# A change to a kernel

A Trainium2 kernel in Tile. Each change is traced through the code before it is run; then its result is given, and at the end why.

## The inputs

From the reference program:

~~~python
D_MODEL = 1024
BATCH = 1
SEQ = 1024
DEPTH = 2
N_MIXERS = 2
EXPAND = 2
D_INNER = EXPAND * D_MODEL
RMS_EPS = 1e-6
GLA_HEADS = 4
GLA_DK = D_MODEL // 2
GLA_DV = D_INNER
GLA_HEAD_K = GLA_DK // GLA_HEADS
GLA_HEAD_V = GLA_DV // GLA_HEADS
GLA_GATE_RANK = 16
GLA_GATE_NORMALIZER = 16.0
GLA_CHUNK = 64
GLA_PROJ = 2 * GLA_DK + 2 * GLA_DV + GLA_GATE_RANK
SSD_HEAD_DIM = 64
SSD_HEADS = D_INNER // SSD_HEAD_DIM
SSD_GROUPS = 8
SSD_HEADS_PER_GROUP = SSD_HEADS // SSD_GROUPS
SSD_STATE = 128
SSD_CONV = 4
SSD_CHUNK = 64
SSD_CONV_DIM = D_INNER + 2 * SSD_GROUPS * SSD_STATE
SSD_PROJ = D_INNER + SSD_CONV_DIM + SSD_HEADS
N_GLA = (DEPTH + 1) // 2
N_SSD = DEPTH // 2
kernel_name = "hybrid_gla_mamba2_interleaved"
_drawn_inputs = setup_inputs
def setup_inputs(seed: int = 0) -> dict:
    key = jax.random.key(seed)
    ks = jax.random.split(key, 17)
    f32 = jnp.float32
    def normal(k, shape, scale):
        return jax.random.normal(k, shape, f32) * scale
    x = jax.random.normal(ks[0], (BATCH, SEQ, D_MODEL), f32)
    norm_w = 1.0 + normal(ks[1], (DEPTH, D_MODEL), 0.02)
    gla_in_proj = normal(ks[2], (N_GLA, D_MODEL, GLA_PROJ), D_MODEL ** -0.5)
    gla_gate_up = normal(ks[3], (N_GLA, GLA_GATE_RANK, GLA_DK), GLA_GATE_RANK ** -0.5)
    gla_gate_bias = normal(ks[4], (N_GLA, GLA_DK), 0.1)
    gla_head_norm = 1.0 + normal(ks[5], (N_GLA, GLA_HEAD_V), 0.02)
    gla_out_proj = normal(ks[6], (N_GLA, GLA_DV, D_MODEL), GLA_DV ** -0.5)
    ssd_in_proj = normal(ks[7], (N_SSD, D_MODEL, SSD_PROJ), D_MODEL ** -0.5)
    ssd_conv_w = normal(ks[8], (N_SSD, SSD_CONV, SSD_CONV_DIM), SSD_CONV ** -0.5)
    ssd_conv_b = normal(ks[9], (N_SSD, SSD_CONV_DIM), 0.02)
    dt0 = jnp.exp(jax.random.uniform(ks[10], (N_SSD, SSD_HEADS), f32, np.log(1e-3), np.log(1e-1)))
    ssd_dt_bias = dt0 + jnp.log(-jnp.expm1(-dt0))
    ssd_a_log = jnp.log(jax.random.uniform(ks[11], (N_SSD, SSD_HEADS), f32, 1.0, 16.0))
    ssd_d = 1.0 + normal(ks[12], (N_SSD, SSD_HEADS), 0.02)
    ssd_gate_norm = 1.0 + normal(ks[13], (N_SSD, D_INNER), 0.02)
    ssd_out_proj = normal(ks[14], (N_SSD, D_INNER, D_MODEL), D_INNER ** -0.5)
    final_norm = 1.0 + normal(ks[15], (D_MODEL,), 0.02)
    return {"x": x, "norm_w": norm_w,
            "gla_in_proj": gla_in_proj, "gla_gate_up": gla_gate_up, "gla_gate_bias": gla_gate_bias,
            "gla_head_norm": gla_head_norm, "gla_out_proj": gla_out_proj,
            "ssd_in_proj": ssd_in_proj, "ssd_conv_w": ssd_conv_w, "ssd_conv_b": ssd_conv_b,
            "ssd_dt_bias": ssd_dt_bias, "ssd_a_log": ssd_a_log, "ssd_d": ssd_d,
            "ssd_gate_norm": ssd_gate_norm, "ssd_out_proj": ssd_out_proj,
            "final_norm": final_norm}
def setup_inputs(seed=0):
    import zlib
    import numpy as np
    out = dict(_drawn_inputs(seed))
    spreads = {}
    factors = {'gla_head_norm': 4.342,
     'ssd_conv_b': 2.975,
     'ssd_d': 7.284,
     'ssd_gate_norm': 4.284,
     'final_norm': 2.861}
    for name, (base, spread) in spreads.items():
        noise = np.random.default_rng([zlib.crc32(name.encode()), seed]).standard_normal(out[name].shape)
        drawn = base * np.exp(spread * noise) if base else spread * noise
        out[name] = __import__('jax').numpy.asarray(drawn.astype(out[name].dtype))
    for name, factor in factors.items():
        out[name] = (out[name] * factor).astype(out[name].dtype)
    return out
~~~

## The kernel

This version passes the check below.

~~~python
from contextlib import ExitStack
import numpy as np
import concourse.bass as bass
import concourse.tile as tile
from concourse import mybir
from concourse._compat import with_exitstack
from concourse.masks import make_identity
F32 = mybir.dt.float32
F32R = mybir.dt.float32r
U8 = mybir.dt.uint8
AF = mybir.ActivationFunctionType
ALU = mybir.AluOpType
P = 128
T = 512
NT = 2
D = 1024
KB = D // P
NC = T // P
EPS = 1e-6
NTMP = 8
LN_EXP = "natural_log_exp_and_others"
GH = 4
DI = 2048
LEVELS = (32, 16, 8, 4, 2, 1)
SG = 8
C_NORM = 0
C_FIN = C_NORM + 16
C_GB = C_FIN + 8
C_HN = C_GB + 4
C_CW = C_HN + 4
C_CB = C_CW + 128
C_GN = C_CB + 32
C_DS = C_GN + 16
C_DTB = C_DS + 16
C_AL = C_DTB + 1
N_PAR = C_AL + 1
@with_exitstack
def hybrid_kernel(ctx: ExitStack, tc: tile.TileContext, xT, w_in0, w_gk, w_up, w_out0,
                  w_in1, w_dt, w_out1, par, masks, tri, out):
    nc = tc.nc
    V, A, G, PE = nc.vector, nc.scalar, nc.gpsimd, nc.tensor
    dma = nc.sync.dma_start
    def pool(name, bufs, **k):
        return ctx.enter_context(tc.tile_pool(name=name, bufs=bufs, **k))
    cst = pool("cst", 1)
    sb = pool("sb", 1)
    psp = pool("psp", 4, space=bass.MemoryType.PSUM)
    psm = pool("psm", 4, space=bass.MemoryType.PSUM)
    dram = pool("dram", 1, space=bass.MemoryType.DRAM)
    cnt = [0]
    def tl(tag, bufs, shape=(P, T), dt=F32):
        cnt[0] += 1
        return sb.tile(list(shape), dt, name=f"{tag}_{cnt[0]}", tag=tag, bufs=bufs)
    def ps(tag):
        cnt[0] += 1
        return (psp if tag == "pp" else psm).tile([P, T], F32, name=f"{tag}_{cnt[0]}", tag=tag)
    def tmp(n=P):
        t = tl("t", NTMP)
        return t[:] if n == P else t[0:n, :]
    def c3(ap, w=P):
        return ap.rearrange("p (n w) -> p n w", w=w)
    pr = cst.tile([P, N_PAR], F32, name="pr")
    dma(pr[:], par)
    ident = cst.tile([P, P], F32, name="ident")
    make_identity(nc, ident)
    ones = cst.tile([P, P], F32, name="ones")
    G.memset(ones[:], 1.0)
    one = ones[:, 0:1]
    msk = cst.tile([P, len(LEVELS) + 1, 64], U8, name="msk")
    trim = cst.tile([P, P], F32, name="trim")
    idd = cst.tile([64, 32], F32, name="idd")
    idr = cst.tile([64, 32], F32R, name="idr")
    onr = cst.tile([P, P], F32R, name="onr")
    V.tensor_copy(onr[:], ones[:])
    ea_log = cst.tile([32, 1], F32, name="ea_log")
    halo = cst.tile([P, 32, 3], F32, name="halo")
    a64 = cst.tile([P, NC, 64], F32, name="a64")
    at = cst.tile([P, NC, P], F32, name="at")
    def late_constants():
        mskf = tmp()
        dma(mskf[:, 0:7 * 64], masks)
        dma(trim[:], tri)
        G.memset(a64[:], 0.0)
        G.memset(at[:], 0.0)
        V.tensor_copy(msk[:].rearrange("p s w -> p (s w)"), mskf[:, 0:7 * 64])
        V.tensor_tensor(idd[:], ident[0:64, 0:32], ident[0:64, 32:64], op=ALU.add)
        V.tensor_copy(idr[:], idd[:])
        A.activation(ea_log[:], pr[0:32, C_AL:C_AL + 1], AF.Exp)
    def col(c, n=P):
        return pr[0:n, c:c + 1]
    x1 = [[dram.tile([P, T], F32, name=f"x1_{k}_{t}") for t in range(NT)] for k in range(KB)]
    S_carry = [dram.tile([P, T], F32, name=f"S_{h}") for h in range(GH)]
    a_cum = [dram.tile([32, T], F32, name=f"a_cum_{t}") for t in range(NT)]
    H_carry = [dram.tile([P, 256], F32, name=f"H_{g}") for g in range(SG)]
    def xsrc(layer, k, t):
        return x1[k][t][:] if layer else xT[k, :, t * T:(t + 1) * T]
    RAWS, SPLIT = 3, 4
    units = []
    raws, parts = {}, {}
    pend = []
    pos = [0]
    END = object()
    def prefetch(i):
        for n in range(len(parts), min(len(raws), i + SPLIT)):
            w, prep = units[n][1], units[n][3:]
            hi = tl("wh", 5, dt=F32R)
            lo = tl("wl", 5, dt=F32R)
            A.copy(hi[:, 0:w], raws[n][:, 0:w])
            G.tensor_tensor(lo[:, 0:w], raws[n][:, 0:w], hi[:, 0:w].bitcast(F32), op=ALU.subtract)
            parts[n] = prep[0](hi, lo) if prep else (hi, lo)
        for n in range(len(raws), min(len(units), len(parts) + RAWS)):
            src, w = units[n][:2]
            raws[n] = tl("wraw", RAWS)
            dma(raws[n][:, 0:w], src)
    def flush():
        while pend:
            pend.pop(0)()
    def run(n, sides):
        for _ in range(n):
            i = pos[0]
            prefetch(i)
            after = list(pend)
            pend.clear()
            units[i][2](*parts[i])
            for f in after:
                f()
            pos[0] += 1
            for s in list(sides):
                s[2] += s[1]
                while s[2] >= 1 and s in sides:
                    s[2] -= 1
                    if next(s[0], END) is END:
                        sides.remove(s)
    def drain(g):
        for _ in g:
            pass
    def mm3(o, lh, ll, rh, rl, first, last):
        PE.matmul(o, lh, rh, start=first, stop=False)
        PE.matmul(o, lh, rl, start=False, stop=False)
        PE.matmul(o, ll, rh, start=False, stop=last)
    def rows_units(src, rh, rl, evac):
        box = []
        def half(hf):
            def f(wh, wl):
                if hf == 0:
                    box.append(ps("pp"))
                for k in range(4):
                    ks = slice(k * P, (k + 1) * P)
                    mm3(box[0][:], wh[:, ks], wl[:, ks], rh[4 * hf + k], rl[4 * hf + k],
                        hf == 0 and k == 0, hf == 1 and k == 3)
                if hf == 1:
                    pend.append(lambda: evac(box[0]))
            return f
        for hf in range(2):
            units.append((src[:, hf * T:(hf + 1) * T], T, half(hf)))
    def small_unit(src, m, rh, rl, evac):
        def prep(wh, wl):
            w2 = tl("w2", 1, (P, KB, 64), F32R)
            for i, w in enumerate((wh, wl)):
                V.tensor_copy(w2[:, :, i * m:(i + 1) * m], c3(w[:, 0:KB * m].bitcast(F32), m))
            return (w2,)
        def f(w2):
            o = ps("pp")
            for k in range(KB):
                PE.matmul(o[0:2 * m, :], w2[:, k, 0:2 * m], rh[k], start=(k == 0), stop=False)
                PE.matmul(o[0:2 * m, :], w2[:, k, 0:2 * m], rl[k], start=False, stop=(k == KB - 1))
            pend.append(lambda: evac(o))
        units.append((src, KB * m, f, prep))
    def rstd_steps(ssum, n, box):
        hi, lo = tl("t", NTMP, dt=F32R)[:], tl("t", NTMP, dt=F32R)[:]
        A.copy(hi, ssum)
        V.tensor_tensor(lo, ssum, hi.bitcast(F32), op=ALU.subtract)
        p = ps("mb")
        PE.matmul(p[:], onr[:], hi, start=True, stop=False)
        PE.matmul(p[:], onr[:], lo, start=False, stop=True)
        yield
        v, l = tmp(), tmp()
        V.tensor_scalar(v, p[:], 1.0 / n, EPS, op0=ALU.mult, op1=ALU.add)
        A.activation(l, v, AF.Ln)
        A.activation(l, l, AF.Exp, scale=-0.5)
        r = tl("rstd", 2)[:]
        V.tensor_tensor(v, v, l, op=ALU.mult)
        V.scalar_tensor_tensor(v, v, -0.5, l, op0=ALU.mult, op1=ALU.mult)
        V.scalar_tensor_tensor(r, v, 1.5, l, op0=ALU.add, op1=ALU.mult)
        box.append(r)
        yield
    def square_into(ss, src, first, eng):
        if first:
            A.activation(ss, src, AF.Square)
        else:
            sq = tmp()
            A.activation(sq, src, AF.Square)
            eng.tensor_tensor(ss, ss, sq, op=ALU.add)
    def loader(layer, t):
        tiles = []
        if layer == 0 and t == 0:
            return lambda k: accs[k]
        def get(k):
            while len(tiles) < min(KB, k + 3):
                tiles.append(tl("xn", 3))
                dma(tiles[-1][:], xsrc(layer, len(tiles) - 1, t))
            return tiles[k][:]
        return get
    def norm_stats(layer, t, box):
        get = loader(layer, t)
        get(0)
        ss = tl("ss", 3)[:]
        for k in range(KB):
            x = get(k)
            square_into(ss, x, k == 0, V)
            yield
        yield from rstd_steps(ss, D, box)
    def norm_apply(layer, t, box, rh, rl):
        get = loader(layer, t)
        get(0)
        r = box[0]
        for k in range(KB):
            x = get(k)
            h = tmp()
            V.scalar_tensor_tensor(h, x, col(C_NORM + layer * KB + k), r, op0=ALU.mult, op1=ALU.mult)
            a = tl(f"hh{k}", 1, dt=F32R)[:]
            b = tl(f"hl{k}", 1, dt=F32R)[:]
            A.copy(a, h)
            V.tensor_tensor(b, h, a.bitcast(F32), op=ALU.subtract)
            rh.append(a)
            rl.append(b)
            if k % 2:
                yield
    accs = {}
    def load_acc(t):
        for k in range(KB):
            accs[k] = tl(f"acc{k}", 1)[:]
            dma(accs[k], xsrc(0, k, t))
            if t:
                yield
    class Gla:
        def __init__(self, t):
            self.t = t
            self.rh, self.rl = [], []
            self.q, self.k, self.v, self.g, self.y = {}, {}, {}, {}, {}
        def gk(self):
            def evac(o):
                low = tmp(32)
                A.copy(low, o[0:32, :])
                st = tl("stp", 2, (96, T), F32R)
                V.tensor_copy(st[0:32, :], low)
                V.tensor_tensor(st[32:64, :], low, st[0:32, :].bitcast(F32), op=ALU.subtract)
                V.tensor_copy(st[64:96, :], low)
                self.low = st[:]
            small_unit(w_gk, 16, self.rh, self.rl, evac)
        def qkv(self, h):
            base = h * 10
            rh, rl = self.rh, self.rl
            def eq(o):
                self.q[h] = tl("m0", 2)[:]
                A.mul(self.q[h], o[:], 128.0 ** -0.5)
            def ek(o):
                self.k[h] = tl("m1", 2)[:]
                A.copy(self.k[h], o[:])
            rows_units(w_in0[base], rh, rl, eq)
            rows_units(w_in0[base + 1], rh, rl, ek)
            banks = []
            def vrow(kb):
                def f(wh, wl):
                    if kb == 0:
                        banks.extend(ps("pp") for _ in range(NC))
                    for c in range(NC):
                        cs = slice(c * P, (c + 1) * P)
                        o = banks[c][:]
                        PE.matmul(o, rh[kb][:, cs], wh[:], start=(kb == 0), stop=False)
                        PE.matmul(o, rh[kb][:, cs], wl[:], start=False, stop=False)
                        PE.matmul(o, rl[kb][:, cs], wh[:], start=False, stop=(kb == KB - 1))
                    if kb == KB - 1:
                        def evac():
                            self.v[h] = []
                            for c in range(NC):
                                vt = tl("v", 6)[:]
                                if c % 2:
                                    V.tensor_copy(vt, banks[c][:])
                                else:
                                    A.copy(vt, banks[c][:])
                                self.v[h].append(vt)
                        pend.append(evac)
                return f
            for kb in range(KB):
                units.append((w_in0[base + 2 + kb // 2][:, (kb % 2) * T:(kb % 2 + 1) * T], T, vrow(kb)))
        def gate(self, h):
            self.g[h] = []
            def eg(o):
                g = tl("sg", 4)[:]
                A.copy(g, o[:])
                self.g[h].append(g)
            for vb in range(4):
                rows_units(w_in0[h * 10 + 6 + vb], self.rh, self.rl, eg)
        def outp(self, h):
            t = self.t
            def unit(fb):
                def f(wh, wl):
                    yh, yl = self.y[h]
                    o = ps("pp")
                    for k in range(4):
                        ks = slice(k * P, (k + 1) * P)
                        mm3(o[:], wh[:, ks], wl[:, ks], yh[k], yl[k], k == 0, k == 3)
                    def evac():
                        V.tensor_tensor(accs[fb], o[:], accs[fb], op=ALU.add)
                        if h == GH - 1:
                            pend.append(lambda: dma(x1[fb][t][:], accs[fb]))
                    pend.append(evac)
                return f
            for fb in range(KB):
                i = (h // 2) * KB + fb
                units.append((w_out0[i][:, (h % 2) * T:(h % 2 + 1) * T], T, unit(fb)))
        def mixer(self, h):
            t = self.t
            q, k = self.q[h], self.k[h]
            wraw = tl("wupr", 1, (96, P))
            dma(wraw[:], w_up[:, h * P:(h + 1) * P])
            wup = tl("wup", 2, (96, P), F32R)
            V.tensor_copy(wup[:], wraw[:])
            V.tensor_tensor(wup[64:96, :], wraw[64:96, :], wup[64:96, :].bitcast(F32), op=ALU.subtract)
            S = None
            if t:
                S = tl("x", 4)[:]
                dma(S, S_carry[h][:])
            yield
            z = ps("mb")
            PE.matmul(z[:], wup[:], self.low, start=True, stop=True)
            yield
            m, l = tmp(), tmp()
            A.activation(l, z[:], AF.Abs, bias=col(C_GB + h))
            V.tensor_scalar(m, z[:], col(C_GB + h), 0.0, op0=ALU.add, op1=ALU.min)
            A.activation(l, l, AF.Exp, scale=-1.0)
            A.activation(l, l, AF.Ln, bias=one)
            b = tl("m2", 1)[:]
            for c in range(NC):
                cs = slice(c * P, (c + 1) * P)
                V.tensor_tensor_scan(b[:, cs], m[:, cs], l[:, cs], 0.0, op0=ALU.add, op1=ALU.subtract)
            yield
            bc = c3(b)
            dec = tl("decg", 2, (P, NC))
            A.activation(dec[:].unsqueeze(2), bc[:, :, P - 1:P], AF.Exp, scale=1.0 / 16)
            kd = tmp()
            V.tensor_tensor(c3(kd), bc[:, :, P - 1:P].to_broadcast([P, NC, P]), bc, op=ALU.subtract)
            A.activation(kd, kd, AF.Exp, scale=1.0 / 16)
            V.tensor_tensor(kd, k, kd, op=ALU.mult)
            yield
            qd = tl("x", 4)[:]
            A.activation(qd, b, AF.Exp, scale=1.0 / 16)
            V.tensor_tensor(qd, q, qd, op=ALU.mult)
            def level(s):
                w = 2 * s
                bv = c3(b, w)
                d = tmp()
                dv = c3(d, w)
                V.tensor_tensor(dv, bv, bv[:, :, s - 1:s].to_broadcast([P, T // w, w]), op=ALU.subtract)
                A.activation(dv[:, :, 0:s], dv[:, :, 0:s], AF.Exp, scale=-1.0 / 16)
                A.activation(dv[:, :, s:w], dv[:, :, s:w], AF.Exp, scale=1.0 / 16)
                V.tensor_tensor(dv[:, :, 0:s], c3(k, w)[:, :, 0:s], dv[:, :, 0:s], op=ALU.mult)
                V.tensor_tensor(dv[:, :, s:w], c3(q, w)[:, :, s:w], dv[:, :, s:w], op=ALU.mult)
                return d
            lv64 = level(64)
            yield
            ptk = ps("mb")
            for c in range(NC):
                cs = slice(c * P, (c + 1) * P)
                PE.transpose(ptk[:, cs], kd[:, cs], ident[:])
            p64 = ps("mb")
            for c in range(NC):
                PE.matmul(p64[0:64, c * 64:(c + 1) * 64], lv64[:, c * P:c * P + 64],
                          lv64[:, c * P + 64:(c + 1) * P], start=True, stop=True)
            lev = [level(LEVELS[0])]
            yield
            ktok = tl("ktok", 1)[:]
            A.copy(ktok, ptk[:])
            A.copy(at[0:64, :, 64:P], c3(p64[0:64, 0:NC * 64], 64))
            lev.append(level(LEVELS[1]))
            yield
            sets = list(LEVELS) + [0]
            for i in range(0, len(sets), 2):
                pg = ps("mb")
                two = sets[i:i + 2]
                for slot, s in enumerate(two):
                    lt, rt = (lev[i + slot],) * 2 if s else (k, q)
                    for c in range(NC):
                        for hh in range(2):
                            cs = slice(c * P + hh * 64, c * P + hh * 64 + 64)
                            PE.matmul(pg[hh * 64:hh * 64 + 64, slot * 256 + c * 64:slot * 256 + (c + 1) * 64],
                                      lt[:, cs], rt[:, cs], start=True, stop=True)
                for s in sets[i + 2:i + 4]:
                    if s:
                        lev.append(level(s))
                yield
                for slot in range(len(two)):
                    V.copy_predicated(
                        a64[:], msk[:, i + slot, :].unsqueeze(1).to_broadcast([P, NC, 64]),
                        c3(pg[:, slot * 256:(slot + 1) * 256], 64))
                if i + 2 < len(sets):
                    yield
            A.copy(at[0:64, :, 0:64], a64[0:64, :, :])
            A.copy(at[64:P, :, 64:P], a64[64:P, :, :])
            yield
            v = self.v[h]
            o = tl("o", 1, (P, 2, NC, 256))
            o = o[:].rearrange("p a c w -> p (a c w)").rearrange("p (b w) -> p b w", b=4)
            nst = NC - 1 if t == NT - 1 else NC
            def state(c):
                if c < nst:
                    p = ps("mb")
                    PE.matmul(p[:], ktok[:, c * P:(c + 1) * P], v[c], start=True, stop=True)
                    return p
            pst = state(0)
            yield
            for c in range(NC):
                cs = slice(c * P, (c + 1) * P)
                po = ps("mb")
                for vb in range(4):
                    vs = slice(vb * P, (vb + 1) * P)
                    if S is not None:
                        PE.matmul(po[:, vs], S[:, vs], qd[:, cs], start=True, stop=False)
                    PE.matmul(po[:, vs], v[c][:, vs], at[:, c, :], start=(S is None), stop=True)
                if c < nst:
                    Sn = tl("x", 4)[:]
                    if S is None:
                        V.tensor_copy(Sn, pst[:])
                    else:
                        V.scalar_tensor_tensor(Sn, S, dec[:, c:c + 1], pst[:], op0=ALU.mult, op1=ALU.add)
                    S = Sn
                    if c == NC - 1:
                        dma(S_carry[h][:], S)
                pst = state(c + 1)
                yield
                A.copy(o[:, :, cs], c3(po[:]))
            yield
            ss = tl("ss", 3)[:]
            for vb in range(4):
                square_into(ss, o[:, vb, :], vb == 0, G)
                if vb % 2:
                    yield
            yield
            box = []
            yield from rstd_steps(ss, 512, box)
            for g in self.g[h]:
                A.activation(g, g, AF.Silu)
            A.preload_act_table_set(LN_EXP)
            yh, yl = [], []
            self.y[h] = yh, yl
            for vb in range(4):
                u = tmp()
                V.scalar_tensor_tensor(u, o[:, vb, :], col(C_HN + vb), box[0], op0=ALU.mult, op1=ALU.mult)
                G.tensor_tensor(u, u, self.g[h][vb], op=ALU.mult)
                yield
                a = tl("yh", 6, dt=F32R)[:]
                c = tl("yl", 6, dt=F32R)[:]
                A.copy(a, u)
                V.tensor_tensor(c, u, a.bitcast(F32), op=ALU.subtract)
                yh.append(a)
                yl.append(c)
    class Ssd:
        def __init__(self, t):
            self.t = t
            self.rh, self.rl = [], []
            self.b, self.c, self.x, self.z, self.y, self.r = {}, {}, {}, {}, {}, []
        def dt(self):
            def evac(o):
                self.s1 = tmp(64)
                A.copy(self.s1, o[0:64, :])
            small_unit(w_dt, 32, self.rh, self.rl, evac)
        def steps(self):
            self.gss = tl("ss", 3)[:]
            yield
            yield
            px = ps("mb")
            PE.matmul(px[0:32, :], idd[:], self.s1, start=True, stop=True)
            yield
            bias = col(C_DTB, 32)
            m, e, u, l = (tmp(32) for _ in range(4))
            A.activation(e, px[0:32, :], AF.Abs, bias=bias)
            V.tensor_scalar(m, px[0:32, :], bias, 0.0, op0=ALU.add, op1=ALU.max)
            A.activation(e, e, AF.Exp, scale=-1.0)
            yield
            V.tensor_scalar(u, e, 1.0, None, op0=ALU.add)
            A.activation(l, u, AF.Ln)
            V.scalar_tensor_tensor(u, u, -1.0, e, op0=ALU.add, op1=ALU.subtract)
            A.activation(e, l, AF.Exp, scale=-1.0)
            yield
            V.tensor_tensor(u, u, e, op=ALU.mult)
            V.tensor_tensor(l, l, u, op=ALU.subtract)
            dt = m
            V.tensor_tensor(dt, l, m, op=ALU.add)
            ac, wd = e, u
            V.tensor_scalar(l, dt, ea_log[:], -1.0, op0=ALU.mult, op1=ALU.mult)
            for c in range(NC):
                cs = slice(c * P, (c + 1) * P)
                V.tensor_tensor_scan(ac[:, cs], ones[0:32, 0:1].to_broadcast([32, P]), l[:, cs], 0.0,
                                     op0=ALU.mult, op1=ALU.add)
            dma(a_cum[self.t][:], ac)
            acs = tl("stp", 2, (96, T), F32R)[0:64, :]
            self.acs = acs
            V.tensor_copy(acs[0:32, :], ac)
            V.tensor_tensor(acs[32:64, :], ac, acs[0:32, :].bitcast(F32), op=ALU.subtract)
            V.tensor_tensor(c3(wd), c3(ac)[:, :, P - 1:P].to_broadcast([32, NC, P]), c3(ac), op=ALU.subtract)
            A.activation(wd, wd, AF.Exp)
            yield
            V.tensor_tensor(wd, wd, dt, op=ALU.mult)
            ex = tl("dcx", 1, (64, 32, NC), F32R)
            V.tensor_tensor(ex[:], idd[:].unsqueeze(2).to_broadcast([64, 32, NC]),
                            c3(acs.bitcast(F32))[:, :, P - 1].unsqueeze(1).to_broadcast([64, 32, NC]),
                            op=ALU.mult)
            yield
            pt = ps("mb")
            for c in range(NC):
                cs = slice(c * P, (c + 1) * P)
                for j, src in enumerate((ac, dt, wd)):
                    o = (c * 3 + j) * 32
                    PE.transpose(pt[:, o:o + 32], src[:, cs], ident[0:32, 0:32])
            pd = ps("mb")
            PE.matmul(pd[:, 0:32 * NC], onr[0:64, :], ex[:].rearrange("p h c -> p (h c)"), start=True, stop=True)
            yield
            tok = tl("tok", 2, (P, NC, 3, 32))
            V.tensor_copy(tok[:].rearrange("p c j h -> p (c j h)"), pt[:, 0:NC * 96])
            self.tok = tok
            self.dec = tl("dec", 2, (P, 32, NC))
            A.activation(self.dec[:].rearrange("p h c -> p (h c)"), pd[:, 0:32 * NC], AF.Exp)
        def conv(self, si, o, dst):
            t = self.t
            raw = tl("raw", 2, (P, T + 3))
            if t == 0:
                G.memset(raw[:, 0:3], 0.0)
            else:
                G.tensor_copy(raw[:, 0:3], halo[:, si, :])
            A.copy(raw[:, 3:], o[:])
            A.activation(dst, o[:], AF.Identity, bias=col(C_CB + si), scale=col(C_CW + 3 * 32 + si))
            for j in range(3):
                V.scalar_tensor_tensor(dst, raw[:, j:j + T], col(C_CW + j * 32 + si), dst,
                                       op0=ALU.mult, op1=ALU.add)
            if t == 0:
                G.tensor_copy(halo[:, si, :], raw[:, T:T + 3])
        def group(self, g, n0=0, n1=6):
            rh, rl = self.rh, self.rl
            if n0 == 0:
                self.x[g], self.z[g] = [], []
            def eb(o):
                self.b[g] = tl("m0", 2)[:]
                self.conv(16 + g, o, self.b[g])
            def ec(o):
                self.c[g] = tl("m1", 2)[:]
                self.conv(24 + g, o, self.c[g])
            def ex(o):
                x = tl("x", 4)[:]
                self.conv(2 * g + len(self.x[g]), o, x)
                self.x[g].append(x)
            def ez(o):
                z = tl("sg", 4)[:]
                A.copy(z, o[:])
                self.z[g].append(z)
            for i in range(n0, n1):
                rows_units(w_in1[g * 6 + i], rh, rl, (eb, ec, ex, ex, ez, ez)[i])
        def outp(self, j, fbs=range(KB)):
            t = self.t
            def unit(fb):
                def f(wh, wl):
                    o = ps("pp")
                    for k in range(4):
                        ks = slice(k * P, (k + 1) * P)
                        yh, yl = self.y[4 * j + k]
                        mm3(o[:], wh[:, ks], wl[:, ks], yh, yl, k == 0, k == 3)
                    if j == 3:
                        x = tl("xn", 3)
                        dma(x[:], xsrc(1, fb, t))
                    def evac():
                        if j == 0:
                            accs[fb] = tl(f"acc{fb}", 1)[:]
                            A.copy(accs[fb], o[:])
                            return
                        a = accs[fb]
                        V.tensor_tensor(a, o[:], a, op=ALU.add)
                        if j < 3:
                            return
                        V.tensor_tensor(a, a, self.r[0], op=ALU.mult)
                        V.tensor_tensor(a, a, x[:], op=ALU.add)
                        if fb == 0:
                            self.fss = tl("ss", 3)[:]
                        square_into(self.fss, a, fb == 0, V)
                    pend.append(evac)
                return f
            for fb in fbs:
                i = (j // 2) * KB + fb
                units.append((w_out1[i][:, (j % 2) * T:(j % 2 + 1) * T], T, unit(fb)))
        def mixer(self, g):
            t, tok, dec = self.t, self.tok, self.dec
            Bt, Ct, X, Z = self.b[g], self.c[g], self.x[g], self.z[g]
            H = [None]
            if t:
                H[0] = tl("Hw", 4, (P, 256))[:]
                dma(H[0], H_carry[g][:])
            def bcast(i):
                CD = [tl("v", 6)[:] for _ in range(2)]
                for hh in range(2):
                    h = 4 * g + 2 * i + hh
                    dma(CD[hh], a_cum[t][h:h + 1, :].to_broadcast([P, T]))
                return CD
            def decays(i, CD):
                M = []
                for hh in range(2):
                    h = 4 * g + 2 * i + hh
                    m = tl("v", 6)[:]
                    for c in range(NC):
                        cs = slice(c * P, (c + 1) * P)
                        V.tensor_scalar(m[:, cs], CD[hh][:, cs], tok[:, c, 0, h:h + 1], 0.0,
                                        op0=ALU.subtract, op1=ALU.min)
                    A.activation(CD[hh], CD[hh], AF.Exp)
                    M.append(m)
                return M
            def exps(M, CD):
                for hh in range(2):
                    A.activation(M[hh], M[hh], AF.Exp)
                    G.tensor_tensor(CD[hh], Ct, CD[hh], op=ALU.mult)
            def outputs(i, M, CD):
                py = ps("mb")
                for c in range(NC):
                    cs = slice(c * P, (c + 1) * P)
                    for part in range(2):
                        for hh in range(2):
                            fs = slice((2 * i + hh) * 64, (2 * i + hh + 1) * 64)
                            o = py[hh * 64:(hh + 1) * 64, cs]
                            if part == 0:
                                if H[c] is not None:
                                    PE.matmul(o, H[c][:, fs], CD[hh][:, cs], start=True, stop=False)
                            else:
                                PE.matmul(o, xdt[:, c, fs], M[hh][:, cs], start=(H[c] is None), stop=True)
                return py
            def gated(i, py):
                kb = 2 * g + i
                y = tmp()
                V.scalar_tensor_tensor(y, X[i], col(C_DS + kb), py[:], op0=ALU.mult, op1=ALU.add)
                G.tensor_tensor(y, y, Z[i], op=ALU.mult)
                return y
            def operand(i, y):
                kb = 2 * g + i
                a = tl("yh", 6, dt=F32R)[:]
                b = tl("yl", 6, dt=F32R)[:]
                A.mul(a, y, col(C_GN + kb))
                V.scalar_tensor_tensor(b, y, col(C_GN + kb), a.bitcast(F32), op0=ALU.mult, op1=ALU.subtract)
                square_into(self.gss, y, kb == 0, G)
                self.y[kb] = (a, b)
            CD = bcast(0)
            for s in (Bt, Ct, *X):
                A.activation(s, s, AF.Silu)
            yield
            for s in Z:
                A.activation(s, s, AF.Silu)
            A.preload_act_table_set(LN_EXP)
            yield
            pcb, pb = ps("mb"), ps("mb")
            for c in range(NC):
                cs = slice(c * P, (c + 1) * P)
                PE.matmul(pcb[:, cs], Bt[:, cs], Ct[:, cs], start=True, stop=True)
            for c in range(NC):
                cs = slice(c * P, (c + 1) * P)
                PE.transpose(pb[:, cs], Bt[:, cs], ident[:])
            M = decays(0, CD)
            yield
            px = [ps("mb") for _ in range(2)]
            for i in range(2):
                for c in range(NC):
                    cs = slice(c * P, (c + 1) * P)
                    PE.transpose(px[i][:, cs], X[i][:, cs], ident[:])
            cbm = tl("m2", 1)[:]
            V.tensor_tensor(c3(cbm), c3(pcb[:]), trim[:].unsqueeze(1).to_broadcast([P, NC, P]), op=ALU.mult)
            btok = tl("ktok", 1)[:]
            A.copy(btok, pb[:])
            exps(M, CD)
            yield
            xx = tl("o", 1, (P, 2, NC, 256))
            xdt, xde = xx[:, 0], xx[:, 1]
            for dst, j in ((xde, 2), (xdt, 1)):
                for i in range(2):
                    h0 = 4 * g + 2 * i
                    V.tensor_tensor(dst[:, :, i * P:(i + 1) * P].rearrange("p c (h f) -> p c h f", h=2),
                                    px[i][:].rearrange("p (c h f) -> p c h f", c=NC, h=2),
                                    tok[:, :, j, h0:h0 + 2].unsqueeze(3).to_broadcast([P, NC, 2, 64]), op=ALU.mult)
            yield
            nst = NC - 1 if t == NT - 1 else NC
            pst = [ps("mb") for _ in range(2)]
            for c in range(nst):
                PE.matmul(pst[c // 2][:, (c % 2) * 256:(c % 2 + 1) * 256], btok[:, c * P:(c + 1) * P], xde[:, c, :],
                          start=True, stop=True)
            for hh in range(2):
                V.tensor_tensor(M[hh], M[hh], cbm, op=ALU.mult)
            yield
            CD1 = bcast(1)
            for c in range(nst):
                s = pst[c // 2][:, (c % 2) * 256:(c % 2 + 1) * 256]
                Hn = tl("Hw", 4, (P, 256))[:]
                if H[c] is None:
                    V.tensor_copy(Hn, s)
                else:
                    V.tensor_tensor(c3(Hn, 64), c3(H[c], 64),
                                    dec[:, 4 * g:4 * g + 4, c:c + 1].to_broadcast([P, 4, 64]), op=ALU.mult)
                    V.tensor_tensor(Hn, Hn, s, op=ALU.add)
                H.append(Hn)
                if c == NC - 1:
                    dma(H_carry[g][:], Hn)
            yield
            py0 = outputs(0, M, CD)
            CD = CD1
            M = decays(1, CD)
            yield
            exps(M, CD)
            y0 = gated(0, py0)
            yield
            operand(0, y0)
            for hh in range(2):
                V.tensor_tensor(M[hh], M[hh], cbm, op=ALU.mult)
            yield
            py1 = outputs(1, M, CD)
            yield
            y1 = gated(1, py1)
            yield
            operand(1, y1)
            if g == SG - 1:
                yield
                yield
                yield from rstd_steps(self.gss, DI, self.r)
        def final(self):
            box = []
            yield from rstd_steps(self.fss, D, box)
            for fb in range(KB):
                a = accs[fb]
                V.scalar_tensor_tensor(a, a, col(C_FIN + fb), box[0], op0=ALU.mult, op1=ALU.mult)
                dma(out[fb, :, self.t * T:(self.t + 1) * T], a)
                yield
    ph = [Gla(0), Gla(1), Ssd(0), Ssd(1)]
    seq = []
    def block(side, *fs):
        n0 = len(units)
        for f in fs:
            f()
        seq.append((len(units) - n0, side))
    def first(p):
        if p < 2:
            return lambda: ph[p].gk(), lambda: ph[p].qkv(0)
        return lambda: ph[p].dt(), lambda: ph[p].group(0)
    box = [[] for _ in ph]
    class Lazy:
        def __init__(self, f):
            self.f, self.g = f, None
        def __iter__(self):
            return self
        def __next__(self):
            if self.g is None:
                self.g = self.f()
            return next(self.g)
    def stats(p):
        return Lazy(lambda: norm_stats(p // 2, p % 2, box[p]))
    def apply(p):
        return Lazy(lambda: norm_apply(p // 2, p % 2, box[p], ph[p].rh, ph[p].rl))
    def mixq(g, h, rate):
        return [[Lazy(lambda: g.mixer(h)), rate, 0.0]]
    block([], *first(0))
    for p in range(2):
        g = ph[p]
        for h in range(GH):
            o = [lambda: g.outp(h - 1)] if h else ([lambda: ph[0].outp(3)] if p else [])
            mix = mixq(g, h, 1.5 if h == p == 0 else 1.1)
            if h < GH - 1:
                if h == 0 and p:
                    block(mix, lambda: g.gate(h), *o)
                    block([[load_acc(1), 1.0, 0.0]], lambda: g.qkv(h + 1))
                else:
                    if h == GH - 2:
                        mix.append([stats(p + 1), 0.5, 0.0])
                    block(mix, lambda: g.gate(h), *o, lambda: g.qkv(h + 1))
            else:
                block(mix, lambda: g.gate(h))
                block([[apply(p + 1), 0.6, 0.0]], *o)
                if p == 0:
                    block([], *first(1))
                else:
                    block([[Lazy(ph[2].steps), 0.8, 0.0]], lambda: ph[2].dt(), lambda: ph[2].group(0, 0, 2))
                    block([], lambda: ph[2].group(0, 2, 6))
    for p in range(2, 4):
        s = ph[p]
        for g in range(SG):
            nxt = [lambda: s.group(g + 1)] if g < SG - 1 else []
            side = mixq(s, g, 1.1)
            if p == 2 and g == SG - 2:
                side.append([stats(3), 1.0, 0.0])
            if p == 3 and g == 1:
                side.append([Lazy(ph[2].final), 1.0, 0.0])
            if g == 0:
                block(side, *nxt, lambda: ph[p - 1].outp(3))
            elif g == SG - 1:
                if p == 2:
                    side.append([apply(3), 0.6, 0.0])
                    block(side, lambda: s.outp(2))
                    block([[Lazy(ph[3].steps), 0.8, 0.0]], *first(3))
                else:
                    block(side, lambda: s.outp(2))
                    block(None, lambda: s.outp(3))
            elif g in (2, 4):
                block(side, *nxt, lambda: s.outp(g // 2 - 1, range(4)))
            elif g in (3, 5):
                block(side, lambda: s.outp(g // 2 - 1, range(4, 8)), *nxt)
            else:
                block(side, *nxt)
    A.preload_act_table_set(LN_EXP)
    drain(load_acc(0))
    drain(stats(0))
    prefetch(-SPLIT)
    prefetch(0)
    drain(apply(0))
    late_constants()
    active = []
    for n, side in seq:
        if side is None:
            for a in active:
                drain(a[0])
            active.clear()
        else:
            active.extend(side)
        run(n, active)
    for a in active:
        drain(a[0])
    flush()
    drain(ph[3].final())
def _cols(v):
    return np.ascontiguousarray(v.reshape(-1, P).T)
def _slab(w):
    n = w.shape[0] // P
    return w.reshape(n, P, w.shape[1]).transpose(1, 0, 2).reshape(P, -1)
def _layout(i):
    f = {k: np.asarray(v) for k, v in i.items()}
    a = {}
    a["xT"] = f["x"][0].T.reshape(KB, P, 1024)
    w = f["gla_in_proj"][0]
    s = []
    for h in range(GH):
        s.append(_slab(w[:, h * P:(h + 1) * P]))
        s.append(_slab(w[:, 512 + h * P:512 + (h + 1) * P]))
        v0 = 1024 + h * 512
        for j in range(4):
            s.append(_slab(w[j * 256:(j + 1) * 256, v0:v0 + 512]))
        for j in range(4):
            c = 3072 + h * 512 + j * P
            s.append(_slab(w[:, c:c + P]))
    a["w_in0"] = np.stack(s)
    a["w_gk"] = _slab(w[:, 5120:5136])
    u = f["gla_gate_up"][0]
    a["w_up"] = np.concatenate([u] * 6, 0)
    def outw(wo):
        return np.stack([_slab(wo[kg * 1024:(kg + 1) * 1024, fb * P:(fb + 1) * P])
                         for kg in range(2) for fb in range(KB)])
    a["w_out0"] = outw(f["gla_out_proj"][0])
    w = f["ssd_in_proj"][0]
    s = []
    for g in range(SG):
        cols = [2048 + 2048 + g * P, 2048 + 3072 + g * P, 2048 + 2 * g * P, 2048 + (2 * g + 1) * P,
                2 * g * P, (2 * g + 1) * P]
        s += [_slab(w[:, c:c + P]) for c in cols]
    a["w_in1"] = np.stack(s)
    a["w_dt"] = _slab(w[:, 6144:6176])
    a["w_out1"] = outw(f["ssd_out_proj"][0])
    par = np.zeros((P, N_PAR), np.float32)
    par[:, C_NORM:C_NORM + 16] = _cols(f["norm_w"])
    par[:, C_FIN:C_FIN + 8] = _cols(f["final_norm"])
    par[:, C_GB:C_GB + 4] = _cols(f["gla_gate_bias"][0])
    par[:, C_HN:C_HN + 4] = _cols(f["gla_head_norm"][0])
    par[:, C_CW:C_CW + 128] = _cols(f["ssd_conv_w"][0])
    par[:, C_CB:C_CB + 32] = _cols(f["ssd_conv_b"][0])
    par[:, C_GN:C_GN + 16] = _cols(f["ssd_gate_norm"][0])
    par[:, C_DS:C_DS + 16] = _cols(np.repeat(f["ssd_d"][0], 64))
    par[0:32, C_DTB] = f["ssd_dt_bias"][0]
    par[0:32, C_AL] = f["ssd_a_log"][0]
    a["par"] = par
    j = np.arange(64)[:, None]
    c = np.arange(64)[None, :]
    m = [((j // (2 * s)) == (c // (2 * s))) & (j % (2 * s) < s) & (c % (2 * s) >= s) for s in LEVELS] + [j == c]
    m = np.stack(m, 1).astype(np.float32)
    a["masks"] = np.concatenate([m, m], 0)
    a["tri"] = (np.arange(P)[None, :] >= np.arange(P)[:, None]).astype(np.float32)
    return {k: np.ascontiguousarray(v) for k, v in a.items()}
_ORDER = ["xT", "w_in0", "w_gk", "w_up", "w_out0", "w_in1", "w_dt", "w_out1", "par", "masks", "tri"]
def kernel(**inputs):
    import concourse.bacc as bacc
    from concourse.bass_utils import run_bass_kernel_spmd
    arrays = _layout(inputs)
    nc = bacc.Bacc("TRN2", target_bir_lowering=False, num_devices=1)
    args = [nc.dram_tensor(n, arrays[n].shape, mybir.dt.from_np(arrays[n].dtype), kind="ExternalInput").ap()
            for n in _ORDER]
    out = nc.dram_tensor("out", (KB, P, 1024), F32, kind="ExternalOutput").ap()
    with tile.TileContext(nc, schedule_with_timeline_sim=True) as tc:
        hybrid_kernel(tc, *args, out)
    r = run_bass_kernel_spmd(nc, [arrays], core_ids=[0])
    return np.ascontiguousarray(r.results[0]["out"].reshape(1024, 1024).T).reshape(1, 1024, 1024)
~~~

## The check

Each version is built for the chip and then run in the instruction-level simulator with its race detector on. The run must end, and the outputs must be finite and agree with the reference within bounds. A version can fail by a data race, a semaphore race, a deadlock, NaN or inf, wrong values, a read of memory that it has not written, or a refusal by the build. The simulator fills memory that was never written with NaN and refuses most reads of bytes that still belong to an earlier tile. Tile gives a tile its slot at its first write; tiles of one tag take their slots in the order in which the code first writes them, while other ready work may be reordered; a deadlock over slots is found when the kernel is built.

## Change 1, to the kernel above

~~~diff
--- before.py
+++ after.py
@@ -151,8 +151,7 @@
                 if hf == 1:
                     pend.append(lambda: evac(box[0]))
             return f
-        for hf in range(2):
-            units.append((src[:, hf * T:(hf + 1) * T], T, half(hf)))
+        return [(src[:, hf * T:(hf + 1) * T], T, half(hf)) for hf in range(2)]
     def small_unit(src, m, rh, rl, evac):
         def prep(wh, wl):
             w2 = tl("w2", 1, (P, KB, 64), F32R)
@@ -178,7 +177,7 @@
         V.tensor_scalar(v, p[:], 1.0 / n, EPS, op0=ALU.mult, op1=ALU.add)
         A.activation(l, v, AF.Ln)
         A.activation(l, l, AF.Exp, scale=-0.5)
-        r = tl("rstd", 2)[:]
+        r = tl("rstd", 3)[:]
         V.tensor_tensor(v, v, l, op=ALU.mult)
         V.scalar_tensor_tensor(v, v, -0.5, l, op0=ALU.mult, op1=ALU.mult)
         V.scalar_tensor_tensor(r, v, 1.5, l, op0=ALU.add, op1=ALU.mult)
@@ -193,8 +192,6 @@
             eng.tensor_tensor(ss, ss, sq, op=ALU.add)
     def loader(layer, t):
         tiles = []
-        if layer == 0 and t == 0:
-            return lambda k: accs[k]
         def get(k):
             while len(tiles) < min(KB, k + 3):
                 tiles.append(tl("xn", 3))
@@ -227,21 +224,45 @@
             if k % 2:
                 yield
     accs = {}
+    def raw_rows(rh, rl, r):
+        ss = tl("ss", 3)[:]
+        for k in range(KB):
+            x = accs[k]
+            w = col(C_NORM + k)
+            a = tl(f"hh{k}", 1, dt=F32R)[:]
+            b = tl(f"hl{k}", 1, dt=F32R)[:]
+            A.mul(a, x, w)
+            V.scalar_tensor_tensor(b, x, w, a.bitcast(F32), op0=ALU.mult, op1=ALU.subtract)
+            rh.append(a)
+            rl.append(b)
+            square_into(ss, x, k == 0, V)
+            yield
+        yield from rstd_steps(ss, D, r)
+        p = ps("mb")
+        for c in range(NC):
+            PE.transpose(p[:, c * P:(c + 1) * P], r[0][:, c * P:(c + 1) * P], ident[:])
+        rt = cst.tile([P, NC], F32, name="rtok")
+        V.tensor_copy(rt[:].unsqueeze(2), c3(p[:])[:, :, 0:1])
+        r.append(rt[:])
     def load_acc(t):
         for k in range(KB):
             accs[k] = tl(f"acc{k}", 1)[:]
             dma(accs[k], xsrc(0, k, t))
-            if t:
-                yield
+            yield
     class Gla:
         def __init__(self, t):
-            self.t = t
+            self.t, self.raw, self.r = t, t == 0, []
             self.rh, self.rl = [], []
             self.q, self.k, self.v, self.g, self.y = {}, {}, {}, {}, {}
+        def plain(self, dst, o):
+            if self.raw:
+                V.tensor_tensor(dst, o, self.r[0][0:dst.shape[0], :], op=ALU.mult)
+            else:
+                A.copy(dst, o)
         def gk(self):
             def evac(o):
                 low = tmp(32)
-                A.copy(low, o[0:32, :])
+                self.plain(low, o[0:32, :])
                 st = tl("stp", 2, (96, T), F32R)
                 V.tensor_copy(st[0:32, :], low)
                 V.tensor_tensor(st[32:64, :], low, st[0:32, :].bitcast(F32), op=ALU.subtract)
@@ -253,12 +274,17 @@
             rh, rl = self.rh, self.rl
             def eq(o):
                 self.q[h] = tl("m0", 2)[:]
-                A.mul(self.q[h], o[:], 128.0 ** -0.5)
+                if self.raw:
+                    V.scalar_tensor_tensor(self.q[h], o[:], 128.0 ** -0.5, self.r[0], op0=ALU.mult, op1=ALU.mult)
+                else:
+                    A.mul(self.q[h], o[:], 128.0 ** -0.5)
             def ek(o):
                 self.k[h] = tl("m1", 2)[:]
-                A.copy(self.k[h], o[:])
-            rows_units(w_in0[base], rh, rl, eq)
-            rows_units(w_in0[base + 1], rh, rl, ek)
+                self.plain(self.k[h], o[:])
+            uq, uk = rows_units(w_in0[base], rh, rl, eq), rows_units(w_in0[base + 1], rh, rl, ek)
+            units.extend([uq[0], uk[0], uq[1], uk[1]] if self.raw and h == 0 else uq + uk)
+            if self.raw and h == 0:
+                self.gk()
             banks = []
             def vrow(kb):
                 def f(wh, wl):
@@ -275,7 +301,9 @@
                             self.v[h] = []
                             for c in range(NC):
                                 vt = tl("v", 6)[:]
-                                if c % 2:
+                                if self.raw:
+                                    A.mul(vt, banks[c][:], self.r[1][:, c:c + 1])
+                                elif c % 2:
                                     V.tensor_copy(vt, banks[c][:])
                                 else:
                                     A.copy(vt, banks[c][:])
@@ -288,10 +316,10 @@
             self.g[h] = []
             def eg(o):
                 g = tl("sg", 4)[:]
-                A.copy(g, o[:])
+                self.plain(g, o[:])
                 self.g[h].append(g)
             for vb in range(4):
-                rows_units(w_in0[h * 10 + 6 + vb], self.rh, self.rl, eg)
+                units.extend(rows_units(w_in0[h * 10 + 6 + vb], self.rh, self.rl, eg))
         def outp(self, h):
             t = self.t
             def unit(fb):
@@ -554,7 +582,7 @@
                 A.copy(z, o[:])
                 self.z[g].append(z)
             for i in range(n0, n1):
-                rows_units(w_in1[g * 6 + i], rh, rl, (eb, ec, ex, ex, ez, ez)[i])
+                units.extend(rows_units(w_in1[g * 6 + i], rh, rl, (eb, ec, ex, ex, ez, ez)[i]))
         def outp(self, j, fbs=range(KB)):
             t = self.t
             def unit(fb):
@@ -738,8 +766,10 @@
             f()
         seq.append((len(units) - n0, side))
     def first(p):
-        if p < 2:
-            return lambda: ph[p].gk(), lambda: ph[p].qkv(0)
+        if p == 0:
+            return (lambda: ph[0].qkv(0),)
+        if p == 1:
+            return lambda: ph[1].gk(), lambda: ph[1].qkv(0)
         return lambda: ph[p].dt(), lambda: ph[p].group(0)
     box = [[] for _ in ph]
     class Lazy:
@@ -757,7 +787,7 @@
         return Lazy(lambda: norm_apply(p // 2, p % 2, box[p], ph[p].rh, ph[p].rl))
     def mixq(g, h, rate):
         return [[Lazy(lambda: g.mixer(h)), rate, 0.0]]
-    block([], *first(0))
+    block([[Lazy(lambda: rows), 1.0, 0.0]], *first(0))
     for p in range(2):
         g = ph[p]
         for h in range(GH):
@@ -805,11 +835,11 @@
             else:
                 block(side, *nxt)
     A.preload_act_table_set(LN_EXP)
-    drain(load_acc(0))
-    drain(stats(0))
-    prefetch(-SPLIT)
-    prefetch(0)
-    drain(apply(0))
+    xs, rows = load_acc(0), raw_rows(ph[0].rh, ph[0].rl, ph[0].r)
+    for k in range(KB):
+        next(xs)
+        next(rows)
+        prefetch(k // 2 - SPLIT + 1)
     late_constants()
     active = []
     for n, side in seq:
~~~

### Trace

1. The diff, hunk by hunk.
- `rows_units` returns its two units instead of appending them.
- Tag `rstd` goes from 2 to 3 slots.
- `loader` loses its `accs` case.
- New `raw_rows` writes `hh0..7`, `hl0..7` and `ss`, runs `rstd_steps`, transposes into an `mb` bank and writes `rtok` in `cst`.
- `load_acc` yields for t=0 too.
- `Gla` gets `raw`, `r` and `plain`. The evacuations of gk, q, k, v and gate multiply by rstd when raw.
- `qkv(0)` interleaves the q and k units and then calls `gk`.
- The Ssd caller extends `units`.
- `first(0)`, the side of block 0 and the prologue change.

2. Are all units still queued? `rows_units` has four call sites: q and k through `units.extend([uq[0], uk[0], uq[1], uk[1]] ...)` or `uq + uk`, the gate, and the Ssd group. All extend. `gk` runs once for `ph[0]` (inside `qkv`, h=0) and once for `ph[1]` (in `first(1)`). Block counts come from `len(units)`, so they follow. No unit is lost or doubled.

3. Prologue, k=0: `next(xs)` starts the DMA into acc0. `next(rows)` reads it and writes hh0 and hl0. `prefetch(-3)` has no raws yet, so it makes no parts and loads raws 0..2. k=1: `prefetch(-3)` makes part 0 and raw 3. k=2: part 1, raw 4. k=4: part 2, raw 5. k=6: part 3, raw 6. k=7: nothing more. With `wraw` at 3 slots, raw n takes over from raw n-3, whose split was written earlier in the same call or before. Parts 0..3 take four of the five `wh` slots. In `run`, `prefetch(1)` makes part 4 (gk) in the fifth, and `prefetch(2)` makes part 5 after unit 0 has been emitted. This closes.

4. Is `r[0]` written before any evacuation names it? After eight nexts `rows` stands at the yield for k=7. The side rate is 1.0. After unit 0 (q first half) comes the ones matmul. After unit 1 (k first half) `box.append(r)` runs. After unit 2 (q second half) come the transposes, `rtok` and the end of the generator. Unit 2 pends `eq`, which is emitted after unit 3 and finds `r[0]`. `ek` follows unit 4, gk's `evac` follows unit 5, and the v evacuation follows unit 12 with `r[1]` present. The interleaving exists for this: q in its old order would have finished at unit 1, with its evacuation after unit 2. The closing line is `units[i][2](*parts[i])` ahead of `for f in after`.

5. `Lazy(lambda: rows)` returns the same half-run generator, so it continues and does not restart. `rows` is assigned before `run` calls it.

6. PSUM. q takes one pp bank and k another; two open groups lie in two banks, so `start` of one cannot clear the other's bits. gk takes the third. `vrow(0)` needs four banks: one free, then q's, k's and gk's. Can the last wait for ever, its evacuation being emitted after unit 5? That evacuation reads gk's bank and `r[0]` and writes `t` and `stp` tiles, and depends on no v matmul. It runs on VectorE while TensorE waits. `ek` likewise depends on no v work. No cycle forms. The `mb` tag has four banks, and two are used in turn.

7. Is the algebra right? `hh + hl = x*w`, without r. r depends on the token only. q, k, g and low have tokens on the free axis, so multiplying by `r[0]` (equal on all partitions, from the all-ones matmul) restores the norm. For low, rows 0:16 and 16:32 are the wh and wl shares, both linear, and `dst.shape[0]` is 32. v has tokens on partitions: the transpose gives p[j, cP+i] = r[i, cP+j]. Column 0 of each chunk is `c3(p[:])[:, :, 0:1]`, [128,4,1], matching `rt[:].unsqueeze(2)`. Partition j of bank c is token cP+j, matched by `self.r[1][:, c:c+1]`. The hi/lo split remains relative to x*w, and rstd is near 1 for normal x, so accuracy is kept.

8. Operands. `V.scalar_tensor_tensor(self.q[h], o[:], ..., self.r[0], ...)` and `plain` have one tensor input in PSUM and one in SBUF; the Trainium skill's PSUM page allows VectorE one tensor input from PSUM. Partitions start at 0 on both sides. `A.mul` with a [128,1] scale is the affine scale that the ScalarE page describes. GpSimd gets no PSUM operand. `ident` and `onr` are written before the loop.

9. Lifetime of `r[0]` against tag `rstd`. It lives until the gate(3) evacuations. mixer 0 and mixer 1 each take a slot and give it back. In the h=2 block, stats(1) (about unit 20 at rate 0.5) holds a second slot until apply(1), and mixer 2 (about unit 24) takes the third. That is three live at once. Could fixed rotation put stats(1) on `r[0]`'s slot? That would be a cycle: gate(3) needs `sg` slots that mixer 2 releases only after its own rstd. But slots come from a free pool, so stats(1) takes a returned one. mixer 3's rstd comes after mixer 2's is done. Three suffice.

10. Space in bytes per partition. `cst`: 928+512+512+448+512+128+128+512+32+384+1024+2048 = 7168, with rtok 7200. 2048-byte slots in `sb`: t 8, wh 5, wl 5, wraw 3, w2 1, rstd 3, ss 3, xn 3, hh 8, hl 8, acc 8, stp 2, m0 2, m1 2, v 6, sg 4, x 4, m2 1, ktok 1, o 4, yh 6, yl 6 = 93, or 190464. The rest: wupr 512, wup 1024, decg 64, dcx 512, tok 3072, dec 1024, raw 4160, Hw 4096 = 14464. Total 212128. The Trainium skill's SBUF page gives 224 less 16 KiB, about 208 KiB. About 700 bytes remain, so it fits, though tightly.

11. Other readers. `accs[k]` is still x when `outp` adds to it. `load_acc(1)` yields as before. `loader(0,1)` keeps its DMA path, and no caller asks for (0,0). apply(1) rewrites `hh` after the gate(3) units have been emitted. Nothing is left open.

12. Weighed: no certain fault was found. The riskiest new access is the long-lived `r[0]`, closed by `tl("rstd", 3)` with free-pool slots; its first read is closed by the q/k interleaving in `units.extend`. The residual doubt is the margin of about 700 bytes and the slot policy. The forecast is a pass.

Verdict before the run: it passes the check (chance of passing: 87 in 100).

### Result

The version passed the check.

## Why change 1 passed

A near version deadlocked:

~~~text
DeadlockException: Deadlock detected!
Tile raw_1534_7085 (needed by I-7086, InstMemset from kernel.py::556) is waiting for a slot of tag 'raw' of pool 'sb' (bufs=2); all of that tag's slots are held by raw_1504_6961, raw_1522_7028.
Tile acc0_917_4288 (needed by I-4289, InstDMACopy from kernel.py::250) is waiting for a slot of tag 'acc0' of pool 'sb' (bufs=1); all of that tag's slots are held by acc0_1_119.
Tile acc1_923_4321 (needed by I-4322, InstDMACopy from kernel.py::250) is waiting for a slot of tag 'acc1' of pool 'sb' (bufs=1); all of that tag's slots are held by acc1_8_133.
[cut]
~~~

From that version to this one:

~~~diff
--- before.py
+++ after.py
@@ -178,5 +178,5 @@
         A.activation(l, v, AF.Ln)
         A.activation(l, l, AF.Exp, scale=-0.5)
-        r = tl("rstd", 2)[:]
+        r = tl("rstd", 3)[:]
         V.tensor_tensor(v, v, l, op=ALU.mult)
         V.scalar_tensor_tensor(v, v, -0.5, l, op0=ALU.mult, op1=ALU.mult)
~~~

The risk is the new long life of `r[0]`. Under change 1 it serves `plain(g, o[:])` up to the last `gate(3)` evacuation, where the kernel before let its rstd go after `norm_apply`.

In the block with `h == GH - 2`, `stats(1)` writes its rstd at its tenth step (rate 0.5, unit 20) and holds it for `apply(1)`. Mixer 2 reaches `tl("rstd", ...)` at its 26th step (rate 1.1, unit 24). Three tiles are then live.

With two slots mixer 2 waits on `r[0]` or on the `stats(1)` tile. `r[0]` is freed only after the `gate(3)` evacuations, which need `sg` slots that mixer 2 frees after its own rstd. The `stats(1)` tile is freed only by `apply(1)`, whose `h = tmp()` tiles take their slots of tag `t` after mixer 2's `u` tiles, and those are first written from mixer 2's own rstd. That is a cycle, and `tl("rstd", 3)` removes it.

The printed message names `raw`, `acc0` and `acc1`; its rstd line is likely in the cut part. `acc0_1_119` still held fits: layer 0's `outp` additions cannot finish without mixer 2. The two versions differ only in the `rstd` count. The deciding rule, a slot is free only after its tile's last reader, comes from the build's slot check and the code.

On a chip. No chip run of this version is shown, and a pass in the simulator leaves that open.

The trace in hindsight. The forecast was right. Step 9 decided it: three live rstd tiles, units 20 and 24, and the `sg` cycle all recount.

Step 4 is false twice. "the v evacuation follows unit 12": unit 12 pends it and it is emitted after unit 13. "q in its old order would have finished at unit 1" and "The interleaving exists for this": the old order put gk at unit 0 and q at units 1 and 2; even uninterleaved without gk, `eq` follows unit 2, while `r[0]` is appended after unit 1. Moving gk matters: at unit 0 its evacuation would precede that append. Step 12 repeats the error in "closed by the q/k interleaving".

Step 10's 212128 bytes recount, with about 700 spare. The pass settles its doubts about space and slot policy for this build.

To carry over. When a change keeps a tile of a shared tag alive across later phases, count the tiles of that tag live at every later allocation, and check whether the long-lived tile's last reader waits on the work that is asking for a slot.
